# A change to a kernel

A Trainium2 kernel in raw Bass for eight cores. Each change is traced through the code before it is run; then its result is given, and at the end why.

## The inputs

From the reference program:

~~~python
D_MODEL = 1024
BATCH = 8
SEQ = 2048
DEPTH = 2
DEC_BATCH = 32
DEC_SEQ = 4
PAST_LEN = 16384
N_A_LAYERS = DEPTH // 2
N_B_LAYERS = DEPTH - N_A_LAYERS
GLA_HEADS = 4
GLA_QK = D_MODEL // 2
GLA_V = D_MODEL
GLA_DK = GLA_QK // GLA_HEADS
GLA_DV = GLA_V // GLA_HEADS
GLA_RANK = 16
GLA_TAU = 16.0
GLA_CHUNK = 64
GLA_IN = 2 * GLA_QK + GLA_V + GLA_RANK + GLA_V
GLA_NORM_EPS = 1e-6
DIL_HEADS = 16
DIL_HD = D_MODEL // DIL_HEADS
DIL_WINDOWS = (128, 512, 2048)
DIL_DILATIONS = (1, 4, 16)
N_GROUPS = len(DIL_WINDOWS)
MAX_WINDOW = max(DIL_WINDOWS)
DIL_SCALE = DIL_HD ** -0.5
ROPE_THETA = 10000.0
D_FF = 2816
FFN_RES = 0.5
ALPHA = (2 * DEPTH) ** 0.25
BETA = (8 * DEPTH) ** -0.25
LN_EPS = 1e-5
N_MOD = 9
def setup_inputs(seed: int = 0) -> dict:
    key = jax.random.key(seed)
    ks = iter(jax.random.split(key, 32))
    def nrm(shape, s):
        return jax.random.normal(next(ks), shape, jnp.float32) * s
    wb = min(MAX_WINDOW, PAST_LEN)
    return {
        'x_prompt': nrm((BATCH, SEQ, D_MODEL), 1.0),
        'x_sample': nrm((DEC_BATCH, DEC_SEQ, D_MODEL), 1.0),
        'state_gla': nrm((N_A_LAYERS, DEC_BATCH, GLA_HEADS, GLA_DK, GLA_DV), 1.0),
        'cache_k': nrm((DEC_BATCH, wb, DIL_HEADS, DIL_HD), 1.0),
        'cache_v': nrm((DEC_BATCH, wb, DIL_HEADS, DIL_HD), 1.0),
        'c_prompt': nrm((BATCH, D_MODEL), 1.0),
        'c_sample': nrm((DEC_BATCH, D_MODEL), 1.0),
        'w_ada': nrm((DEPTH, D_MODEL, N_MOD * D_MODEL), 0.01),
        'b_ada': nrm((DEPTH, N_MOD * D_MODEL), 0.01),
        'ln_g': 1.0 + nrm((DEPTH, 3, D_MODEL), 0.02),
        'ln_b': nrm((DEPTH, 3, D_MODEL), 0.02),
        'w_ffn1_up': nrm((DEPTH, D_MODEL, 2 * D_FF), D_MODEL ** -0.5),
        'w_ffn1_down': nrm((DEPTH, D_FF, D_MODEL), D_FF ** -0.5 * BETA),
        'w_ffn2_up': nrm((DEPTH, D_MODEL, 2 * D_FF), D_MODEL ** -0.5),
        'w_ffn2_down': nrm((DEPTH, D_FF, D_MODEL), D_FF ** -0.5 * BETA),
        'w_in_a': nrm((N_A_LAYERS, D_MODEL, GLA_IN), D_MODEL ** -0.5),
        'w_gate2_a': nrm((N_A_LAYERS, GLA_RANK, GLA_QK), GLA_RANK ** -0.5),
        'b_gate_a': nrm((N_A_LAYERS, GLA_QK), 0.1),
        'g_onorm_a': 1.0 + nrm((N_A_LAYERS, GLA_DV), 0.02),
        'w_out_a': nrm((N_A_LAYERS, GLA_V, D_MODEL), GLA_V ** -0.5 * BETA),
        'w_ada_kv': nrm((D_MODEL, 2 * D_MODEL), 0.01),
        'b_ada_kv': nrm((2 * D_MODEL,), 0.01),
        'w_kv': nrm((D_MODEL, 2 * DIL_HEADS * DIL_HD), D_MODEL ** -0.5),
        'w_q_b': nrm((N_B_LAYERS, D_MODEL, N_GROUPS * DIL_HEADS * DIL_HD), D_MODEL ** -0.5),
        'w_out_b': nrm((N_B_LAYERS, DIL_HEADS * DIL_HD, D_MODEL), (DIL_HEADS * DIL_HD) ** -0.5 * BETA),
    }
~~~

## The kernel

This version passes the check below. Parts that the changes do not touch are left out, as marked.

~~~python
import numpy as np
from contextlib import ExitStack
import concourse.bass as bass
import concourse.mybir as mybir
from concourse.bass_utils import run_bass_kernel_spmd
F32 = mybir.dt.float32
BF16 = mybir.dt.bfloat16
I8 = mybir.dt.int8
AF = mybir.ActivationFunctionType
ALU = mybir.AluOpType
AX = mybir.AxisListType
D = 1024
KC = 8
T = 2048
NSMP = 16
NT = T + NSMP
DFF = 2816
NJ = 22
ALPHA = (2 * 2) ** 0.25
LN_EPS = 1e-5
EPSP = LN_EPS / (ALPHA * ALPHA)
GLA_IN = 3088
BIG = 3.38e38
DKS = 128 ** -0.5
HALVES = [[(0, 512), (512, 512)], [(1024, 512), (1536, 512), (2048, 16)]]
TILES = [(0, 512), (512, 512), (1024, 512), (1536, 512), (2048, 16)]
VT_TILES = [(i * 128, 128) for i in range(16)] + [(2048, 16)]
LOS = [lo for lo, n in TILES]
FFN_LI = (0, 2, 3, 5)
GLA_LI = 1
ATT_LI = 4
def mk(ap, dims):
    return bass.AP(ap.tensor, ap.offset, [list(d) for d in dims])
def split_last(ap, a, b):
    d = list(ap.ap)
    st, c = d[-1]
    assert c == a * b
    return mk(ap, d[:-1] + [(st * b, a), (st, b)])
def bcast_last(ap, n):
    return mk(ap, list(ap.ap) + [(0, n)])
def cols(ap, c0, dims):
    v = ap[:, c0:c0 + 1]
    return mk(v, [v.ap[0]] + list(dims))
def by_token(ap, n):
    return mk(ap, list(ap.ap)[:-1] + [(1, 32), (32, 4), (128, 4)]) if n == 512 else ap
def tok_order(ap, n):
    return mk(ap, list(ap.ap)[:-1] + [(16, 32), (4, 4), (1, 4)]) if n == 512 else ap
UP = {}
RES = {}
LNT = {}
for f_ in range(4):
    for hi_, tiles_ in enumerate(HALVES):
        for j_ in range(NJ):
            for lo_, n_ in tiles_:
                UP[f_, hi_, j_, lo_] = len(UP)
for li_ in range(6):
    if li_ in FFN_LI:
        for tiles_ in HALVES:
            for c_ in range(KC):
                for lo_, n_ in tiles_:
                    RES[li_, lo_, c_] = len(RES)
    else:
        for lo_ in LOS:
            for c_ in range(KC):
                RES[li_, lo_, c_] = len(RES)
    for lo_ in LOS:
        LNT[li_, lo_] = len(LNT)
def xn_no(li, lo, c):
    return LNT[li, lo] * KC + c
QU = [(c_, g_, lo_, n_) for tiles_ in HALVES for c_ in range(KC) for g_ in range(3) for lo_, n_ in tiles_]
QN = {(c_, g_, lo_): i_ for i_, (c_, g_, lo_, n_) in enumerate(QU)}
NQ0 = KC * 3 * 2
NSTEP = KC * 4 * 2
NSET = 3 * NSTEP
NSU = 32
MOD = {}
for li_ in (0, 1, 2, "kv", 3):
    for lo_ in LOS[:4]:
        for k_ in range(KC):
            MOD[li_, lo_, k_] = len(MOD)
for k_ in range(KC):
    for lo_ in LOS[:2]:
        MOD["q", lo_, k_] = len(MOD)
for key_, los_ in (("q", LOS[2:4]), (5, LOS[2:4])):
    for lo_ in los_:
        for k_ in range(KC):
            MOD[key_, lo_, k_] = len(MOD)
SMOD = {key_: i_ for i_, key_ in enumerate((0, 1, 2, "kv", 3, "q", 5))}
def build_program():
    nc = bass.Bass("TRN2", target_bir_lowering=False)
    es = ExitStack()
    def din(name, shape, dt=F32):
        return nc.dram_tensor(name, list(shape), dt, kind="ExternalInput").ap()
    def dout(name, shape, dt=F32):
        return nc.dram_tensor(name, list(shape), dt, kind="ExternalOutput").ap()
# ... lines 96 to 126 left out
    kscr = nc.dram_tensor("kscr", [KC, 128, T], BF16, kind="Internal").ap()
    vscr = nc.dram_tensor("vscr", [NT, 1536], BF16, kind="Internal").ap()
    qscr = nc.dram_tensor("qscr", [KC, 4, 128, 1536], BF16, kind="Internal").ap()
    st_s = dout("st_s", [4, 128, 4, 256])
    def sb(name, shape, dt):
        return es.enter_context(nc.sbuf_tensor(name, list(shape), dt))[:]
    def ps(name, shape, dt):
        return es.enter_context(nc.psum_tensor(name, list(shape), dt))[:]
    def sem(name):
        return es.enter_context(nc.semaphore(name))
    def at(name, off, shape, dt):
        if off == 0:
            with nc.sbuf_tensor(name, list(shape), dt) as t:
                return t[:]
        with nc.sbuf_tensor("gap_" + name, [128, off], I8):
            with nc.sbuf_tensor(name, list(shape), dt) as t:
                return t[:]
# ... lines 144 to 153 left out
    qbd = sb("qbd", [128, KC, 4, 24], BF16)
    qs_t = mk(cin_sb, [cin_sb.ap[0], (16, 2), (1, 16)])
    psF = ps("psF", [128, 8, 512], F32)
    psB = psF[:, 7, :].bitcast(BF16)
# ... lines 158 to 167 left out
    d_wup = [sem("d_wup0"), sem("d_wup1"), sem("d_wup2")]
# ... lines 169 to 185 left out
    d_qz = [sem("d_qz0"), sem("d_qz1")]
    d_kt = [sem("d_kt0"), sem("d_kt1")]
    d_msk = sem("d_msk")
    d_ck = [sem("d_ck0"), sem("d_ck1")]
# ... lines 190 to 245 left out
    a_sq = sem("a_sq")
    v_ss = sem("v_ss")
    a_rs4 = sem("a_rs4")
    v_rs4 = sem("v_rs4")
    v_on = sem("v_on")
    p_ont = sem("p_ont")
    v_sr = sem("v_sr")
    v_vst1 = sem("v_vst1")
    p_kp = sem("p_kp")
    a_xb = sem("a_xb")
    p_sw = sem("p_sw")
    v_kt1 = sem("v_kt1")
    v_kt2 = sem("v_kt2")
    v_ko = sem("v_ko")
    a_kb = sem("a_kb")
    p_vp = sem("p_vp")
    a_vo = sem("a_vo")
    v_vb = sem("v_vb")
    p_qp = sem("p_qp")
    a_qxb = sem("a_qxb")
    p_qsw = sem("p_qsw")
    v_qt1 = sem("v_qt1")
    v_qt2 = sem("v_qt2")
    g_qo = sem("g_qo")
    v_qs = sem("v_qs")
    g_init = sem("g_init")
    p_s = sem("p_s")
    a_p = sem("a_p")
    v_mk = sem("v_mk")
    p_vv = sem("p_vv")
    a_nl = sem("a_nl")
    v_nm = sem("v_nm")
    p_ckt = sem("p_ckt")
    v_ckt = sem("v_ckt")
    p_cs = sem("p_cs")
    a_cp = sem("a_cp")
    v_cm = sem("v_cm")
    v_cg = sem("v_cg")
    p_co = sem("p_co")
    v_crd = sem("v_crd")
    v_co = sem("v_co")
    wada_buf = [at("wada%d" % i, i * 18432, [128, KC, 1152], BF16) for i in range(2)]
    f_h0 = at("f_h0", 0, [128, KC, 1024], BF16)
    f_h1 = at("f_h1", 0, [128, KC, 1040], BF16)
    f_g = at("f_g", 16640, [128, NJ, 1040], BF16)
    f_wdn = [at("f_wdn%d" % i, 62400 + i * 5632, [128, NJ, 128], BF16) for i in range(2)]
    f_wup = [at("f_wup%d" % i, 73664 + i * 4096, [128, 2, KC, 128], BF16) for i in range(3)]
    f_z = [at("f_z%d" % i, 85952 + i * 1024, [128, 512], BF16) for i in range(6)]
    f_sa = [at("f_sa%d" % i, 92096 + i * 2048, [128, 512], F32) for i in range(2)]
    f_mu, f_va, f_rs = {}, {}, {}
    for i, pair in enumerate(((0, 1024), (512, 1536))):
        for j, (nm, dct) in enumerate((("f_mu", f_mu), ("f_va", f_va), ("f_rs", f_rs))):
            dct[pair[0]] = dct[pair[1]] = at(nm + str(i), 96192 + (i * 3 + j) * 2048, [128, 512], F32)
# ... lines 299 to 333 left out
    k_vst = [at("k_vst%d" % i, 67840 + i * 3072, [128, KC, 192], BF16) for i in range(2)]
    k_wada = [at("k_wada%d" % i, 73984 + i * 6144, [128, KC, 384], BF16) for i in range(2)]
    k_xb = [at("k_xb%d" % i, 86272 + i * 1024, [128, 512], BF16) for i in range(2)]
    k_cos = at("k_cos", 88320, [128, NT], F32)
    k_sin = at("k_sin", 96576, [128, NT], F32)
    k_t1 = at("k_t1", 104832, [128, 512], F32)
    k_t2 = at("k_t2", 106880, [128, 512], F32)
    k_out = [at("k_out%d" % i, 108928 + i * 2048, [128, 512], F32) for i in range(2)]
    k_vout = at("k_vout", 113024, [128, 1024], F32)
    k_tmp16 = at("k_tmp16", 117120, [128, KC, 16], F32)
    q_h0 = f_h0
    q_h1 = at("q_h1", 16640, [128, KC, 1040], BF16)
    q_w = [at("q_w%d" % i, 113280 + i * 6144 if i < 2 else 33280 + (i - 2) * 6144, [128, KC, 384], BF16) for i in range(KC)]
    q_xb = [at("q_xb%d" % i, 70144 + i * 1024, [128, 512], BF16) for i in range(2)]
    q_t1 = [at("q_t1%d" % i, 72192 + i * 2048, [128, 512], F32) for i in range(2)]
    q_t2 = [at("q_t2%d" % i, 76288 + i * 2048, [128, 512], F32) for i in range(2)]
    q_st = [at("q_st%d" % i, 80384 + i * 1024, [128, 512], BF16) for i in range(4)]
    q_cs1 = at("q_cs1", 84480, [128, 2, 1040], F32)
    q_cs0 = at("q_cs0", 125568, [128, 2, 1024], F32)
    oT = {0: at("oT0", 0, [128, KC, 512], BF16), 512: at("oT1", 8192, [128, KC, 512], BF16),
          T: at("oTs", 16384, [128, KC, 16], BF16),
          1024: at("oT2", 16640, [128, KC, 512], BF16), 1536: at("oT3", 24832, [128, KC, 512], BF16)}
    t_msk = at("t_msk", 33280, [128, 1408], BF16)
    t_kt = [at("t_kt0", 133760, [128, T], BF16), at("t_kt1", 36096, [128, T], BF16)]
    t_v = [at("t_v0", 92800, [128, 3, 16, 192], BF16), at("t_v1", 40192, [128, 3, 16, 192], BF16)]
    t_nf = at("t_nf", 62208, [128, 512], F32)
    t_qz = [[at("t_qz0%d" % i, 125568 + i * 3072, [128, 3, 512], BF16) for i in range(2)],
            [at("t_qz1%d" % i, 66304 + i * 3072, [128, 3, 512], BF16) for i in range(2)]]
    t_P = [at("t_P%d" % i, 84480 + i * 2048, [128, 1024], BF16) for i in range(4)]
    c_kt = [at("c_kt%d" % i, 58624 + i * 1792, [128, 896], BF16) for i in range(2)]
    c_P = [at("c_P%d" % i, 81856 + i * 768, [128, 192], F32) for i in range(2)]
    c_pg = [at("c_pg%d" % i, 83392 + i * 128, [128, 8, 8], BF16) for i in range(2)]
    c_rd = at("c_rd", 83648, [128, 8], F32)
    c_k = [at("c_k%d" % i, 111232 + i * 7168, [128, 7, 256], BF16) for i in range(2)]
    c_v = [at("c_v%d" % i, 111232 + i * 7168 + 3584, [128, 7, 256], BF16) for i in range(2)]
    c_vn = at("c_vn", 131712, [16, KC, 128], BF16)
    o_w = at("o_w", 92800, [128, KC, 1024], BF16)
    o_mu = [at("o_mu%d" % i, 111232 + i * 6144, [128, 512], F32) for i in range(2)]
    o_va = [at("o_va%d" % i, 113280 + i * 6144, [128, 512], F32) for i in range(2)]
    o_rs = [at("o_rs%d" % i, 115328 + i * 6144, [128, 512], F32) for i in range(2)]
    o_t = [at("o_t%d" % i, 123520 + i * 2048, [128, 512], F32) for i in range(2)]
    o_tmp16 = at("o_tmp16", 127616, [128, KC, 16], F32)
    ADA1_END = 24
    wada1_w = [k_wada[i % 2] for i in range(ADA1_END)]
    def bank(b, n, p=128):
        return psF[0:p, b, 0:n]
    def ln_bufs(li, lo, n):
        if li in FFN_LI:
            return f_mu[lo][:, 0:n], f_va[lo][:, 0:n], f_rs[lo][:, 0:n], f_t
        if li == GLA_LI:
            return g_tf[3][:, 0:n], g_tf[4][:, 0:n], g_tf[5][:, 0:n], (g_tf[6], g_tf[7])
        p = (lo // 512) % 2
        return o_mu[p][:, 0:n], o_va[p][:, 0:n], o_rs[p][:, 0:n], o_t
    def z_bufs(li, i, lo, n):
        zb = g_z if li == GLA_LI else f_z
        zb, zq = zb[(i % 3) * 2], zb[(i % 3) * 2 + 1]
        return zb[:, 0:n], (zq[:, 0:n] if lo < T else zb[:, n:2 * n]), (None if lo < T else zb[:, 0:2 * n])
    def stat_banks(li, lo, n):
        if lo >= T:
            return psF[:, 6, 0:n], psF[:, 6, n:2 * n]
        p = (lo // 512) % 2 if li != GLA_LI else 0
        return psF[:, 2 * p, 0:n], psF[:, 2 * p + 1, 0:n]
    def y_bank(li, i, n):
        return psF[:, (2 if li == GLA_LI else 4) + i % 2, 0:n]
    def pe_stat(e, li, lo, n, c):
        i = RES[li, lo, c]
        zb, zq, both = z_bufs(li, i, lo, n)
        mu, e2 = stat_banks(li, lo, n)
        e.wait_ge(a_z, i + 1)
        if lo >= T:
            e.matmul(psF[:, 6, 0:2 * n], lhsT=ones_b, rhs=both, start=(c == 0), stop=(c == KC - 1)).then_inc(p_stat, 1)
            return
        e.matmul(mu, lhsT=ones_b, rhs=zb, start=(c == 0), stop=(c == KC - 1))
        e.matmul(e2, lhsT=ones_b, rhs=zq, start=(c == 0), stop=(c == KC - 1)).then_inc(p_stat, 1)
    def dve_res(e, li, lo, n, c, mod_t, g_oc):
        i = RES[li, lo, c]
        Y = y_bank(li, i, n)
# ... lines 411 to 421 left out
    def act_z(e, li, lo, n, c):
        i = RES[li, lo, c]
        zb, zq, _ = z_bufs(li, i, lo, n)
        xs = x[:, c, lo:lo + n]
        e.wait_ge(v_res, i + 1)
        if i >= 3:
            e.wait_ge(p_stat, i - 2)
        e.activation(out=zb, in_=xs, func=AF.Identity)
        e.activation(out=zq, in_=xs, func=AF.Square).then_inc(a_z, 1)
    def act_ln_stats(e, li, lo, n):
        L = LNT[li, lo]
        mu, va, rs, _ = ln_bufs(li, lo, n)
        mu_ps, e2_ps = stat_banks(li, lo, n)
        e.wait_ge(p_stat, RES[li, lo, KC - 1] + 1)
        e.activation(out=mu, in_=mu_ps, func=AF.Identity)
        e.activation(out=va, in_=mu_ps, func=AF.Square).then_inc(a_mu, 1)
        e.wait_ge(v_var, L + 1)
        e.activation(out=rs, in_=va, func=AF.Ln, bias=EPSP, scale=1.0).then_inc(a_sd, 1)
        e.wait_ge(a_sd, L + 1)
        e.activation(out=rs, in_=rs, func=AF.Exp, scale=-0.5).then_inc(a_rs, 1)
    def dve_ln_stats(e, li, lo, n):
        L = LNT[li, lo]
        mu, va, rs, _ = ln_bufs(li, lo, n)
        mu_ps, e2_ps = stat_banks(li, lo, n)
        e.wait_ge(a_mu, L + 1)
        e.tensor_tensor(out=va, in0=e2_ps, in1=va, op=ALU.subtract).then_inc(v_var, 1)
    def dve_ln_x(e, li, lo, n, c):
        i = xn_no(li, lo, c)
        mu, va, rs, tb = ln_bufs(li, lo, n)
        t1 = tb[i % 2][:, 0:n]
        xs = x[:, c, lo:lo + n]
        e.wait_ge(a_rs, LNT[li, lo] + 1)
        if i >= 2:
            e.wait_ge(a_xn, i - 1)
        e.tensor_tensor(out=t1, in0=xs, in1=mu, op=ALU.subtract).then_inc(v_t1, 1)
        e.wait_ge(v_t1, i + 1)
        e.tensor_tensor(out=t1, in0=t1, in1=rs, op=ALU.mult).then_inc(v_t2, 1)
    def act_ln_x(e, li, lo, n, c):
        i = xn_no(li, lo, c)
        tb = ln_bufs(li, lo, n)[3]
        e.wait_ge(v_t2, i + 1)
        xs, t = x[:, c, lo:lo + n], tb[i % 2][:, 0:n]
        if li == GLA_LI:
            xs, t = by_token(xs, n), tok_order(t, n)
        e.activation(out=xs, in_=t, func=AF.Identity, bias=lnp_sb[:, 1, li, c:c + 1],
                     scale=lnp_sb[:, 0, li, c:c + 1]).then_inc(a_xn, 1)
    def act_mod1(e, dst, lo, n, k, mod_t, sh_oc, sc_oc, li_before):
        if li_before is not None:
            e.wait_ge(a_xn, xn_no(li_before, lo, k) + 1)
        e.activation(out=dst[:, k, :], in_=x[:, k, lo:lo + n], func=AF.Identity, bias=mod_t[:, sh_oc + k, 0:1],
                     scale=mod_t[:, sc_oc + k, 0:1]).then_inc(a_mod, 1)
    def dve_mod1(e, dst, lo, n, k, mod_t, sh_oc, sc_oc, li_before):
        e.wait_ge(a_xn, xn_no(li_before, lo, k) + 1)
        e.tensor_scalar(out=dst[:, k, :], in0=x[:, k, lo:lo + n], scalar1=mod_t[:, sc_oc + k, 0:1], scalar2=mod_t[:, sh_oc + k, 0:1],
                        op0=ALU.mult, op1=ALU.add).then_inc(v_mod, 1)
    def act_mod(e, dst, lo, n, mod_t, sh_oc, sc_oc, li_before):
        for k in range(KC):
            act_mod1(e, dst, lo, n, k, mod_t, sh_oc, sc_oc, li_before)
    def dve_smod(e, dst, mod_t, sh_oc, sc_oc, key, tmp):
        i_ = x[:, :, T:NT]
        e.tensor_tensor(out=split_last(tmp, 4, 4), in0=split_last(i_, 4, 4), in1=bcast_last(mod_t[:, sc_oc:sc_oc + 8, 1:5], 4), op=ALU.mult).then_inc(v_smod, 1)
        e.wait_ge(v_smod, 2 * SMOD[key] + 1)
        e.tensor_tensor(out=split_last(dst, 4, 4), in0=split_last(tmp, 4, 4), in1=bcast_last(mod_t[:, sh_oc:sh_oc + 8, 1:5], 4), op=ALU.add).then_inc(v_smod, 1)
    def pe_wait_mod(e, key, lo):
        if key == 5 and lo < 1024:
            e.wait_ge(v_mod, KC * (lo // 512 + 1))
        elif lo < T:
            e.wait_ge(a_mod, MOD[key, lo, KC - 1] + 1)
        else:
            e.wait_ge(v_smod, 2 * SMOD[key] + 2)
    def sp_prologue(e):
        e.dma_start(out=x, in_=xin).then_inc(d_x, 16)
        e.dma_start(out=cin_sb, in_=cin).then_inc(d_cin, 16)
        e.dma_start(out=lnp_sb, in_=lnp).then_inc(d_const, 16)
        e.dma_start(out=bada_sb, in_=b_ada).then_inc(d_const, 16)
        e.dma_start(out=badakv_sb, in_=b_adakv).then_inc(d_const, 16)
    def pool_prologue(e):
        e.dma_start(out=cstb, in_=cstb_d).then_inc(d_cstb, 16)
        for i in range(10):
            if i >= 2:
                e.wait_ge(p_ada, i - 1)
            if i < 8:
                e.dma_start(out=wada_buf[i % 2], in_=w_ada[0, i]).then_inc(d_wada[i % 2], 16)
            else:
                e.dma_start(out=wada_buf[i % 2][:, :, 0:1024], in_=w_adakv[i - 8]).then_inc(d_wada[i % 2], 16)
    def act_prologue(e):
        e.wait_ge(d_cin, 16)
        e.activation(out=sct, in_=cin_sb, func=AF.Silu).then_inc(s_sct, 1)
    def pe_prologue(e):
        e.wait_ge(s_sct, 1)
        for i in range(10):
            e.wait_ge(d_wada[i % 2], 16 * (i // 2 + 1))
            nol, b, oc0 = (9, 0, i * 9) if i < 8 else (8, 2, (i - 8) * 8)
            for ol in range(nol):
                o = psF[:, b, (oc0 + ol) * 5:(oc0 + ol) * 5 + 5]
                for k in range(KC):
                    m = e.matmul(o, lhsT=wada_buf[i % 2][:, k, ol * 128:(ol + 1) * 128], rhs=sct[:, k, :], start=(k == 0), stop=(k == KC - 1))
            m.then_inc(p_ada, 1)
    def dve_derive(e, mo, s, n0):
        for i, coef in ((1, None), (4, None), (7, None), (2, 0.5 / ALPHA), (5, 1.0 / ALPHA), (8, 0.5 / ALPHA)):
            v = mo[:, i * 8:(i + 1) * 8, :]
            if i == 1:
                e.wait_ge(s, n0)
            if coef is None:
                e.tensor_scalar_add(out=v, in0=v, scalar1=1.0).then_inc(s, 1)
            else:
                e.tensor_scalar(out=v, in0=v, scalar1=1.0, scalar2=coef, op0=ALU.add, op1=ALU.mult).then_inc(s, 1)
    def dve_prologue(e):
        e.wait_ge(d_const, 48)
        e.wait_ge(p_ada, 8)
        pv = mk(psF[:, 0, 0:360], [psF[:, 0, 0:360].ap[0], (5, 72), (1, 5)])
        e.tensor_tensor(out=mods[:, 0], in0=pv, in1=bcast_last(bada_sb[:, 0, :], 5), op=ALU.add).then_inc(v_mods, 1)
        dve_derive(e, mods[:, 0], v_mods, 1)
        e.wait_ge(p_ada, 10)
        pv = mk(psF[:, 2, 0:80], [psF[:, 2, 0:80].ap[0], (5, 16), (1, 5)])
        e.tensor_tensor(out=modkv, in0=pv, in1=bcast_last(badakv_sb, 5), op=ALU.add).then_inc(v_modkv, 1)
        e.wait_ge(v_modkv, 1)
        v = modkv[:, 8:16, :]
        e.tensor_scalar_add(out=v, in0=v, scalar1=1.0).then_inc(v_modkv, 1)
    def ffn_mods(f):
        sh, sc, g = (0, 8, 16) if f % 2 == 0 else (48, 56, 64)
        return mods[:, f // 2], sh, sc, g
    def wup_no(f, hi, j):
        return (f * 2 + hi) * NJ + j
    def wdn_no(f, hi, c):
        return (f * 2 + hi) * KC + c
    def pool_ffn(e, f):
        for hi in range(2):
            for j in range(NJ):
                i = wup_no(f, hi, j)
                if hi == 0:
                    pool_ffn_enter(e, f, j)
                if i >= 3 and (hi > 0 or j >= 3):
                    pf, ph, pj = (f, hi, j - 3) if j >= 3 else (f, hi - 1, j - 3 + NJ)
                    e.wait_ge(p_upu, UP[pf, ph, pj, HALVES[ph][-1][0]] + 1)
                e.dma_start(out=f_wup[i % 3], in_=w_up[f, j]).then_inc(d_wup[i % 3], 16)
            for c in range(KC):
                i = wdn_no(f, hi, c)
                if c >= 2 or hi > 0:
                    ph, pc = (hi, c - 2) if c >= 2 else (hi - 1, c - 2 + KC)
                    e.wait_ge(p_y, RES[FFN_LI[f], HALVES[ph][-1][0], pc] + 1)
                e.dma_start(out=f_wdn[i % 2], in_=w_dn[f, c]).then_inc(d_wdn[i % 2], 16)
    def pool_ffn_enter(e, f, j):
        if f == 1 and j == 0:
            e.wait_ge(p_ont, 20)
        elif f == 2 and j == 0:
            e.wait_ge(p_vp, 17)
            e.wait_ge(p_sw, 40)
            for s, n in ((d_kscr[0], 16), (d_kscr[1], 16), (d_vscr[0], 9), (d_vscr[1], 8)):
                e.wait_ge(s, 16 * n)
        elif f == 3 and j == 0:
            for i in range(4):
                e.wait_ge(d_qst[i], 16 * 24)
        elif f == 3 and j == 2:
            e.wait_ge(v_co, 2 * NSU)
            e.wait_ge(v_nm, NSTEP)
    def pe_ffn(e, f):
        li = FFN_LI[f]
        for hi, tiles in enumerate(HALVES):
            h0 = tiles[0][0]
            f_h = (f_h0, f_h1)[hi]
            for j in range(NJ):
                w = wup_no(f, hi, j)
                wt = f_wup[w % 3]
                e.wait_ge(d_wup[w % 3], 16 * (w // 3 + 1))
                for lo, n in tiles:
                    u = UP[f, hi, j, lo]
                    if j == 0:
                        pe_wait_mod(e, li, lo)
                        if hi == 1 and lo == 1024:
                            e.wait_ge(a_mu, LNT[li, 512] + 1)
                            e.wait_ge(v_var, LNT[li, 512] + 1)
                        if hi == 0 and lo == 0 and f == 0:
                            e.wait_ge(v_modkv, 2)
                        if hi == 0 and lo == 0 and f > 0:
                            pe_ffn_enter(e, f)
                    if u >= 2:
                        e.wait_ge(a_silu, u - 1)
# ... lines 600 to 610 left out
            for c in range(KC):
                w = wdn_no(f, hi, c)
                e.wait_ge(d_wdn[w % 2], 16 * (w // 2 + 1))
                for lo, n in tiles:
                    i = RES[li, lo, c]
                    Y = y_bank(li, i, n)
# ... lines 617 to 638 left out
    def ln_left(li):
        los = LOS[2:] if li in FFN_LI else LOS[3:]
        return [(li, lo, 512 if lo < T else 16, c) for lo in los for c in range(KC)]
# ... lines 642 to 644 left out
        before = {0: None, 1: GLA_LI, 2: 2, 3: ATT_LI}[f]
# ... lines 646 to 722 left out
    def gt(ti):
        lo, n = TILES[ti]
        return lo, n, (4 if lo >= T else 128)
# ... lines 726 to 831 left out
    def pe_chunk(e, ti, ck):
# ... lines 833 to 836 left out
        S_ = g_sbf[g % 2]
# ... lines 838 to 857 left out
        else:
            e.wait_ge(v_ginit, 3)
        o_ps = mk(psF[0:nt, 4, :], [psF[0:nt, 4, :].ap[0], (256, 4), (1, 256)])
        for h in range(4):
            e.matmul(o_ps[:, h, :], lhsT=A_[0:nt, h, 0:nt], rhs=g_v[0:nt, ck, h * 256:(h + 1) * 256], start=True, stop=False)
# ... lines 863 to 867 left out
        else:
            e.wait_ge(v_s, 4 * g)
        u_ps = mk(psF[:, 2, :], [psF[:, 2, :].ap[0], (256, 4), (1, 256)])
        for h in range(4):
            m = e.matmul(u_ps[:, h, :], lhsT=K_[0:nt, h, :], rhs=g_v[0:nt, ck, h * 256:(h + 1) * 256], start=True, stop=True)
# ... lines 873 to 877 left out
    def act_gla(e):
        li = GLA_LI
        for ti in range(5):
# ... lines 881 to 885 left out
            for h in range(4):
# ... lines 887 to 902 left out
                cl = ctok
                src_ = mk(tq[:, cl - 1:cl], [tq[:, cl - 1:cl].ap[0], (cl, 4)])
                if ti > 0 and h == 0:
                    e.wait_ge(v_s, 16 * ti)
                e.wait_ge(a_tq, gh + 1)
                e.activation(out=g_el[:, h, :], in_=src_, func=AF.Identity).then_inc(a_el, 1)
            for ck in range(4):
                e.wait_ge(p_v, 4 * ti + ck + 1)
                vp = mk(psF[0:ctok, 0, :], [psF[0:ctok, 0, :].ap[0], (1, 1024)])
                e.activation(out=g_v[0:ctok, ck, :], in_=vp, func=AF.Identity).then_inc(a_v, 1)
            for c in range(KC):
# ... lines 914 to 926 left out
    def act_chunk(e, ti, ck):
        lo, n, nt = gt(ti)
        g = 4 * ti + ck
        e.wait_ge(p_kt, g + 1)
        pb = mk(psB[0:nt, 0:512], [psB[0:nt, 0:512].ap[0], (128, 4), (1, 128)])
        e.activation(out=g_kt[g % 2][0:nt], in_=pb, func=AF.Identity).then_inc(a_kt, 1)
        for h in range(4):
# ... lines 934 to 944 left out
        e.wait_ge(p_o, g + 1)
        o_ps = mk(psF[0:nt, 4, :], [psF[0:nt, 4, :].ap[0], (256, 4), (1, 256)])
        sqv = g_sq[0:nt]
        if g > 0:
# ... lines 949 to 984 left out
    def dve_chunk(e, ti, ck):
# ... lines 986 to 990 left out
        if g >= 2:
            e.wait_ge(p_o, g - 1)
        cm = mk(causal_f[0:nt, 0:nt], [causal_f[0:nt, 0:nt].ap[0], (0, 4), (1, nt)])
        e.tensor_tensor(out=g_at[g % 2][0:nt, :, 0:nt], in0=mk(atp, [atp.ap[0], (128, 4), (1, nt)]), in1=cm, op=ALU.mult).then_inc(v_at, 1)
        u_ps = mk(psF[:, 2, :], [psF[:, 2, :].ap[0], (256, 4), (1, 256)])
        e.wait_ge(p_u, g + 1)
        for h in range(4):
# ... lines 998 to 1003 left out
        e.reciprocal(out=g_rs4[0:nt, :], in_=g_rs4[0:nt, :]).then_inc(v_rs4, 1)
        o_ps = mk(psF[0:nt, 4, :], [psF[0:nt, 4, :].ap[0], (256, 4), (1, 256)])
        e.wait_ge(v_rs4, g + 1)
        if g >= 2:
# ... lines 1008 to 1010 left out
        m.then_inc(v_on, 1)
        pbv = mk(psB[:, 0:1], [psB[:, 0:1].ap[0], (128, KC), (1, nt)])
        srv = g_sr[:, :, cs]
        e.wait_ge(p_ont, g + 1)
        e.tensor_tensor(out=srv, in0=pbv, in1=srv, op=ALU.mult).then_inc(v_sr, 1)
    KV_UNITS = [(c, lo, n) for c in range(KC) for lo, n in TILES]
    KST = {(c, lo): i for i, (c, lo) in enumerate((c, lo) for c in range(KC) for lo in LOS[:4])}
    def pool_kv(e):
        e.wait_ge(p_y, RES[2, T, KC - 1] + 1)
        e.dma_start(out=k_w, in_=w_kv_d).then_inc(d_wkv, 16)
        for i in range(ADA1_END):
            if i >= 2:
                e.wait_ge(p_ada1, i - 1)
            pc, sp_ = divmod(i, 3)
            e.dma_start(out=wada1_w[i], in_=w_ada[1, pc][:, :, sp_ * 384:(sp_ + 1) * 384]).then_inc(d_wada1[i % 2], 16)
    def sp_kv(e):
# ... lines 1027 to 1029 left out
        for u in range(40):
            if u > 0:
                sp_kv_store(e, u - 1)
            if u % 2 == 1 and u // 2 < 17:
# ... lines 1034 to 1037 left out
                e.wait_ge(v_vb, vi + 1)
                e.dma_start(out=vscr_rows(lo, nt), in_=mk(k_vst[vi % 2][0:nt], [k_vst[vi % 2][0:nt].ap[0], (1, 1536)])).then_inc(d_vscr[vi % 2], 16)
        sp_kv_store(e, 39)
    def vscr_rows(lo, nt):
        if nt < 128:
            return vscr[lo:lo + nt, :]
        return bass.AP(vscr.tensor, int(vscr.offset) + (lo // 512 * 512 + lo // 128 % 4) * 1536, [[4 * 1536, 4], [16 * 1536, 32], [1, 1536]])
    def sp_kv_store(e, u):
        c, lo, n = KV_UNITS[u]
        e.wait_ge(v_ko, u + 1)
        e.dma_start(out=k_fm[:, c, lo:lo + n], in_=k_out[u % 2][:, 0:n]).then_inc(d_kout[u % 2], 16)
        if lo < T:
            i = KST[c, lo]
            e.wait_ge(a_kb, u + 1)
            e.dma_start(out=kscr[c, :, lo:lo + n], in_=k_st[i % 2]).then_inc(d_kscr[i % 2], 16)
# ... lines 1053 to 1075 left out
    def pe_kv_swap(e, u):
        c, lo, n = KV_UNITS[u]
        e.wait_ge(a_xb, u + 1)
        if u >= 2:
            e.wait_ge(v_kt2, u - 1)
        e.matmul(bank(4 + u % 2, n), lhsT=pswap_b, rhs=k_xb[u % 2][:, 0:n], start=True, stop=True).then_inc(p_sw, 1)
    def pe_kv_v(e, vi):
        lo, nt = VT_TILES[vi]
        if vi == 0:
            for lo_ in LOS:
                pe_wait_mod(e, "kv", lo_)
        else:
            e.wait_ge(a_vo, vi)
            e.wait_ge(v_vb, vi)
        for hf in range(2):
            for k in range(KC):
                m = e.matmul(psF[0:nt, 2 + hf, :], lhsT=k_h[:, k, lo:lo + nt], rhs=k_w[:, k, 1024 + hf * 512:1024 + (hf + 1) * 512], start=(k == 0), stop=(k == KC - 1))
        m.then_inc(p_vp, 1)
    def act_kv(e):
        for lo, n in TILES[:4]:
            act_mod(e, k_h[:, :, lo:lo + n], lo, n, modkv, 0, 8, 2)
        for u, (c, lo, n) in enumerate(KV_UNITS):
# ... lines 1098 to 1103 left out
            if u % 2 == 1 and u // 2 < 17:
# ... lines 1105 to 1107 left out
                if vi > 0:
                    e.wait_ge(d_vout, 16 * vi)
                vp = mk(psF[0:nt, 2, :], [psF[0:nt, 2, :].ap[0], (1, 1024)])
                e.activation(out=k_vout[0:nt, :], in_=vp, func=AF.Identity).then_inc(a_vo, 1)
        act_kv_kb(e, 39)
    def act_kv_kb(e, u):
        c, lo, n = KV_UNITS[u]
        kb = ks_all[:, c, :]
        e.wait_ge(v_ko, u + 1)
        if lo < T:
            i = KST[c, lo]
            kb = k_st[i % 2]
            if i >= 2:
                e.wait_ge(d_kscr[i % 2], 16 * (i // 2))
        e.activation(out=tok_order(kb, n), in_=by_token(k_out[u % 2][:, 0:n], n), func=AF.Identity).then_inc(a_kb, 1)
    def dve_kv(e):
# ... lines 1124 to 1128 left out
        for u in range(40):
            if u > 0:
                dve_kv_rope(e, u - 1)
            if u == ADA1_END:
                e.wait_ge(p_ada1, ADA1_END)
                pv = mk(psF[:, 6, 0:360], [psF[:, 6, 0:360].ap[0], (5, 72), (1, 5)])
                e.tensor_tensor(out=mods[:, 1], in0=pv, in1=bcast_last(bada_sb[:, 1, :], 5), op=ALU.add).then_inc(v_mod1, 1)
                dve_derive(e, mods[:, 1], v_mod1, 1)
            if u % 2 == 1 and u // 2 < 17:
# ... lines 1138 to 1143 left out
                else:
                    e.wait_ge(v_vst1, 2)
                vp = mk(psF[0:nt, 2, :], [psF[0:nt, 2, :].ap[0], (128, KC), (64, 2), (1, 64)])
                vo = k_vst[vi % 2][0:nt]
                e.tensor_copy(out=mk(vo, [vo.ap[0], (192, KC), (128, 2), (1, 64)]), in_=vp).then_inc(v_vb, 1)
        dve_kv_rope(e, 39)
    def dve_kv_rope(e, u):
# ... lines 1151 to 1163 left out
    def pool_q(e):
        e.memset(qbd, 0.0).then_inc(g_init, 1)
        for c in range(KC):
            if c == 0:
# ... lines 1168 to 1171 left out
            e.dma_start(out=q_w[c], in_=w_q_d[c]).then_inc(d_wq[c], 16)
        for u, (c, g, lo, n) in enumerate(QU):
            if u == QN[5, 0, 1024]:
                e.wait_ge(p_qp, QN[2, 2, T] + 1)
                e.dma_start(out=t_msk, in_=msk_d).then_inc(d_msk, 16)
                e.wait_ge(g_qo, QST[5, 0, 1024])
                pool_att_init(e, 0)
                e.wait_ge(g_init, 3)
            if lo < T:
                i = QST[c, g, lo]
# ... lines 1182 to 1188 left out
    QST = {(c, g, lo): i for i, (c, g, lo) in enumerate((c, g, lo) for c, g, lo, n in QU if lo < T)}
    def sp_q(e):
# ... lines 1191 to 1194 left out
        for i in range(2):
            e.dma_start(out=q_cs1[:, i, :], in_=ropet[i][:, 1024:NT]).then_inc(d_cs[1], 16)
        for u, (c, g, lo, n) in enumerate(QU):
            if u == NQ0 + 12:
                sp_att_first(e)
# ... lines 1200 to 1203 left out
    QBANK = (4, 5, 7)
    def pe_q(e):
        for u, (c, g, lo, n) in enumerate(QU):
            first = lo in (0, 1024)
            if g == 0:
# ... lines 1209 to 1220 left out
            if u > 0:
                pe_q_swap(e, u - 1)
        pe_q_swap(e, len(QU) - 1)
    def pe_q_swap(e, u):
        n = QU[u][3]
        e.wait_ge(a_qxb, u + 1)
        if u >= 2:
            e.wait_ge(v_qt2, u - 1)
        elif u == 0:
            e.wait_ge(a_mu, LNT[3, 1024] + 1)
            e.wait_ge(v_var, LNT[3, 1024] + 1)
        e.matmul(bank(u % 2, n), lhsT=pswap_b, rhs=q_xb[u % 2][:, 0:n], start=True, stop=True).then_inc(p_qsw, 1)
    def act_q(e):
        left = ln_left(3)
        for u, (c, g, lo, n) in enumerate(QU):
            e.wait_ge(p_qp, u + 1)
            if u >= 2:
                e.wait_ge(p_qsw, u - 1)
            e.activation(out=q_xb[u % 2][:, 0:n], in_=bank(QBANK[u % 3], n), func=AF.Identity).then_inc(a_qxb, 1)
            if u % 2 == 0 and u > 0 and left:
                li, lo_, n_, c_ = left.pop(0)
                act_ln_x(e, li, lo_, n_, c_)
                if lo_ < T:
                    act_mod1(e, q_h1[:, :, lo_ - 1024:lo_ - 1024 + n_], lo_, n_, c_, mods[:, 1], 24, 32, li)
    def dve_q(e):
        left = ln_left(3)
        for u, (c, g, lo, n) in enumerate(QU):
            if u == 0:
                e.wait_ge(d_cs[0], 32)
# ... lines 1250 to 1254 left out
            if u % 2 == 1 and left:
                dve_ln_x(e, *left.pop(0))
                if not left:
                    e.wait_ge(a_xn, xn_no(3, T, KC - 1) + 1)
                    dve_smod(e, q_h1[:, :, 1024:1040], mods[:, 1], 24, 32, "q", tmp16)
        dve_q_t2(e, len(QU) - 1)
    def q_cs(u, i):
        c, g, lo, n = QU[u]
        return q_cs0[:, i, lo:lo + n] if u < NQ0 else q_cs1[:, i, lo - 1024:lo - 1024 + n]
    def q_t(u, i):
        c, g, lo, n = QU[u]
        return (q_t1, q_t2)[i][QST[c, g, lo] % 2] if lo < T else qs_t[:, i, :]
    def dve_q_t1(e, u):
        c, g, lo, n = QU[u]
        e.wait_ge(a_qxb, u + 1)
        if lo < T and QST[c, g, lo] >= 2:
            e.wait_ge(g_qo, QST[c, g, lo] - 1)
        elif lo >= T and u > NQ0 + 2:
            e.wait_ge(v_qs, 2 * (c * 3 + g))
        e.tensor_tensor(out=q_t(u, 0), in0=bank(QBANK[u % 3], n), in1=q_cs(u, 0), op=ALU.mult).then_inc(v_qt1, 1)
    def dve_q_t2(e, u):
        c, g, lo, n = QU[u]
        e.wait_ge(p_qsw, u + 1)
        e.tensor_tensor(out=q_t(u, 1), in0=bank(u % 2, n), in1=q_cs(u, 1), op=ALU.mult).then_inc(v_qt2, 1)
        if lo >= T:
            e.wait_ge(v_qt1, u + 1)
            e.wait_ge(v_qt2, u + 1)
            if c == 0 and g == 0:
                e.wait_ge(g_init, 1)
            for hh in range(2):
                r = slice(hh * 64, hh * 64 + 64)
                e.tensor_tensor(out=qbd[r, c, :, hh * 12 + g * 4:hh * 12 + g * 4 + 4], in0=split_last(qs_t[r, 0, :], 4, 4), in1=split_last(qs_t[r, 1, :], 4, 4), op=ALU.add).then_inc(v_qs, 1)
    def att_step(st):
        return st // 8, st // 2 % 4, st % 2
    def pool_att_init(e, par):
        if par == 0:
            e.wait_ge(v_qt1, NQ0)
            e.wait_ge(v_qt2, NQ0)
        else:
            e.wait_ge(p_qsw, len(QU))
        e.memset(t_qz[par][0][64:128], 0.0).then_inc(g_init, 1)
        e.memset(t_qz[par][1][0:64], 0.0).then_inc(g_init, 1)
    def pool_att(e):
        for j in range(16):
            s, q = j // 4, j % 4
            if j == 0:
                e.wait_ge(p_qp, len(QU))
            if j >= 2:
                e.wait_ge(p_co, 2 * (j - 1))
            for cache, dst in ((cache_k, c_k[j % 2]), (cache_v, c_v[j % 2])):
                o = int(cache[s].offset) + q * 256
                for t in range(4):
                    src = bass.AP(cache.tensor, o + t * 1024, [[16 * 1024, 32], [512 * 1024, 3], [1, 256]])
                    e.dma_start(out=dst[t * 32:(t + 1) * 32, 0:3, :], in_=src).then_inc(d_ck[j % 2], 16)
                src = bass.AP(cache.tensor, o + 1536 * 1024, [[1024, 128], [128 * 1024, 4], [1, 256]])
                e.dma_start(out=dst[:, 3:7, :], in_=src).then_inc(d_ck[j % 2], 16)
        e.wait_ge(p_vv, 24 * 7)
        e.dma_start(out=o_w, in_=w_ob_d).then_inc(d_wob, 16)
    def sp_kvload(e, c, part):
        vt = t_v[c % 2]
        o = int(vscr.offset) + c * 192
        if part == 0:
            e.dma_start(out=t_kt[c % 2], in_=kscr[c]).then_inc(d_kt[c % 2], 16)
            e.dma_start(out=vt[:, 0, :, :], in_=bass.AP(vscr.tensor, o, [[1536, 128], [128 * 1536, 16], [1, 192]])).then_inc(d_vpm[c % 2], 16)
        elif part == 1:
            for r in range(4):
                src = bass.AP(vscr.tensor, o + r * 1536, [[4 * 1536, 128], [512 * 1536, 4], [1, 192]])
                e.dma_start(out=vt[:, 1, r * 4:(r + 1) * 4, :], in_=src).then_inc(d_vpm[c % 2], 16)
        else:
            e.dma_start(out=vt[:, 2, :, :], in_=bass.AP(vscr.tensor, o, [[16 * 1536, 128], [1536, 16], [1, 192]])).then_inc(d_vpm[c % 2], 16)
    def sp_qload(e, i):
        c, w = i // 4, i % 4
        for g in range(3):
            k = QST[c, g, w * 512]
            e.wait_ge(d_qst[k % 4], 16 * (k // 4 + 1))
        for hh in range(2):
            r = slice(hh * 64, hh * 64 + 64)
            dst = t_qz[i % 2][hh][r]
            e.dma_start(out=mk(dst, [dst.ap[0], (1, 1536)]), in_=qscr[c, w, r]).then_inc(d_qz[i % 2], 16)
    def sp_att_first(e):
        e.wait_ge(a_xn, xn_no(3, T, KC - 1) + 1)
        e.wait_ge(v_qt1, NQ0)
        e.wait_ge(v_qt2, NQ0)
        for part in range(3):
            sp_kvload(e, 0, part)
        sp_qload(e, 0)
        for hh in range(2):
            src = bass.AP(vscr.tensor, int(vscr.offset) + T * 1536 + hh * 128, [[1536, 16], [192, KC], [1, 64]])
            e.dma_start(out=c_vn[:, :, hh * 64:hh * 64 + 64], in_=src).then_inc(d_vn, 16)
    def sp_att(e):
        e.wait_ge(p_qsw, len(QU))
        for i in range(1, 32):
            if i >= 2:
                e.wait_ge(p_s, 6 * (i - 1))
            sp_qload(e, i)
            if i % 4 > 0 and i // 4 < 7:
                if i % 4 == 1 and i > 1:
                    e.wait_ge(p_vv, 24 * (i // 4))
                sp_kvload(e, i // 4 + 1, i % 4 - 1)
    def att_mms(st, j):
        c, w, hh = att_step(st)
        K = t_kt[c % 2]
        q0 = (32, 16)
        if j == 0:
            b = [(128, 256, 0, 4 * w, (0, 16)), (384, 128, 0, 4 * w + 3, (24, 8)), (512, 256, 0, 4 * w + 1, (8, 16)), (768, 256, 0, 4 * w + 2, (16, 16))]
            if w > 0:
                b.insert(0, (0, 128, 0, 4 * w - 1, (0, 8)))
            return [(o, n, g, t, cols(K, t * 128, [(1, 128)]), q[0], [q0, (1, q[1])]) for o, n, g, t, q in b]
        if j == 1:
            ws = (w, w - 1) if w > 0 else (w,)
            return [(i * 512 + s * 128, 128, 1, s * 4 + wk, cols(K, wk * 512 + s, [(4, 128)]), s * 128, [(1, 128)]) for i, wk in enumerate(ws) for s in range(4)]
        return [(r * 32, 32, 2, r % 4 * 4 + r // 4, cols(K, r % 4 * 4 + r // 4, [(16, 128)]), r * 32, [(1, 32)]) for r in range(16)]
    def att_cols(st, j):
        w = st // 2 % 4
        return (128 if w == 0 else 0, 1024) if j == 0 else (0, 512 if w == 0 or j == 2 else 1024)
    def slot(n, lo, hi):
        v = psF[:, 2 * (n % 2) + lo // 512, lo % 512:lo % 512 + 1]
        return mk(v, [v.ap[0], (1, hi - lo)])
    def pe_att(e):
        e.wait_ge(v_qt1, len(QU))
        e.wait_ge(v_qt2, len(QU))
        for n in range(NSET + 2):
            if n < NSET:
                pe_att_s(e, n)
            if n >= 2:
                m = n - 2
                pe_att_v(e, m)
                if m % 6 == 0:
                    pe_smp_t(e, m // 6)
                elif m % 6 == 2:
                    pe_smp_s(e, m // 6)
                elif m % 6 == 5:
                    pe_smp_v(e, m // 6)
    def pe_att_s(e, n):
        st, j = divmod(n, 3)
        c, w, hh = att_step(st)
        if st % 8 == 0 and j == 0:
            e.wait_ge(d_kt[c % 2], 16 * (c // 2 + 1))
        if hh == 0 and j == 0:
            i = st // 2
            e.wait_ge(d_qz[i % 2], 32 * (i // 2 + 1))
            if i < 2:
                e.wait_ge(g_init, 3 + 2 * i)
        if n >= 2:
            e.wait_ge(a_p, n - 1)
        Q = t_qz[st // 2 % 2][hh]
        for o, nn, g, t, kk, qc, dims in att_mms(st, j):
            m = e.matmul(slot(n, o, o + nn), lhsT=kk, rhs=cols(Q[:, g, :], qc, dims), start=True, stop=True)
        m.then_inc(p_s, 1)
    def pe_att_v(e, n):
        st, j = divmod(n, 3)
        c, w, hh = att_step(st)
        if st % 8 == 0 and j == 0:
            e.wait_ge(d_vpm[c % 2], 96 * (c // 2 + 1))
        if j == 0 and st >= 2:
            e.wait_ge(v_nm, st - 1)
        e.wait_ge(v_mk, n + 1)
        acc = psF[:, 4 + st % 2, :]
        P = t_P[n % 4]
        for i, (o, nn, g, t, kk, qc, dims) in enumerate(att_mms(st, j)):
            m = e.matmul(cols(acc, qc, dims), lhsT=t_v[c % 2][:, g, t, hh * 64:hh * 64 + 128], rhs=P[:, o:o + nn], start=(j == 0 and i == 0), stop=(j == 2 and i == 15), skip_group_check=True)
        m.then_inc(p_vv, 1)
    def act_att(e):
        for n in range(NSET + 3):
            if n < NSET:
                st, j = divmod(n, 3)
                e.wait_ge(p_s, n + 1)
                if n >= 4:
                    e.wait_ge(p_vv, n - 3)
                lo, hi = att_cols(st, j)
# ... lines 1425 to 1429 left out
    def heads(st):
        return (slice(0, 64), slice(64, 128)) if st % 2 == 0 else (slice(64, 128), slice(0, 64))
    def act_att_n(e, st):
        num, den = heads(st)
        nf = t_nf[num]
        e.wait_ge(p_vv, 3 * st + 3)
        if st >= 2:
            e.wait_ge(v_nm, st - 1)
        e.activation(out=nf, in_=psF[den, 4 + st % 2, :], func=AF.Ln).then_inc(a_nl, 1)
        e.wait_ge(a_nl, 2 * st + 1)
        e.activation(out=nf, in_=nf, func=AF.Exp, scale=-1.0).then_inc(a_nl, 1)
    def dve_att(e):
        e.wait_ge(d_msk, 16)
        for n in range(NSET + 3):
            if n < NSET:
                dve_att_m(e, n)
            if n % 3 == 2 and n >= 5:
                dve_att_n(e, (n - 5) // 3)
            if n % 6 == 3 and n < NSET:
                dve_smp_k(e, n // 6)
            if n % 6 == 5:
# ... lines 1451 to 1453 left out
    def dve_att_m(e, n):
        st, j = divmod(n, 3)
        w = st // 2 % 4
        lo, hi = att_cols(st, j)
        P = t_P[n % 4]
# ... lines 1459 to 1462 left out
        elif j == 1:
            a = (hi - lo) // 512
            pv, mv = mk(P, [p0, (512, a), (128, 4), (1, 128)]), mk(t_msk[:, 1024:1025], [m0, (128, a), (0, 4), (1, 128)])
        else:
            pv, mv = mk(P, [p0, (32, 16), (1, 32)]), mk(t_msk[:, 1280 + 32 * w:1281 + 32 * w], [m0, (0, 16), (1, 32)])
        e.wait_ge(a_p, n + 1)
        e.tensor_tensor(out=pv, in0=pv, in1=mv, op=ALU.min).then_inc(v_mk, 1)
    def dve_att_n(e, st):
        c, w, hh = att_step(st)
        e.wait_ge(a_nl, 2 * st + 2)
        num = heads(st)[0]
        e.tensor_tensor(out=oT[w * 512][num, c, :], in0=psF[num, 4 + st % 2, :], in1=t_nf[num], op=ALU.mult).then_inc(v_nm, 1)
    def pe_smp_t(e, u):
        j = u // 2
        if u % 2 == 0:
            e.wait_ge(d_ck[j % 2], 160 * (j // 2 + 1))
        if u > 0:
            e.wait_ge(v_ckt, u)
        for tile in range(7):
            m = e.transpose(psB[:, tile * 128:(tile + 1) * 128], c_k[j % 2][:, tile, u % 2 * 128:u % 2 * 128 + 128], ident_b)
        m.then_inc(p_ckt, 1)
    def dve_smp_k(e, u):
        e.wait_ge(p_ckt, u + 1)
        if u >= 2:
            e.wait_ge(p_cs, u - 1)
        e.tensor_copy(out=c_kt[u % 2], in_=psB[:, 0:896]).then_inc(v_ckt, 1)
    def pe_smp_s(e, u):
        s, c = u // 8, u % 8
        if u == 0:
            e.wait_ge(v_qs, 48)
        e.wait_ge(v_ckt, u + 1)
        if u > 0:
            e.wait_ge(v_co, 2 * u)
        q = qbd[:, c, s, :]
        for tile in range(7):
            e.matmul(psF[:, 6, tile * 24:tile * 24 + 24], lhsT=c_kt[u % 2][:, tile * 128:(tile + 1) * 128], rhs=q, start=True, stop=True)
        e.matmul(psF[0:16, 6, 168:192], lhsT=ks_all[:, c, :], rhs=q, start=True, stop=True).then_inc(p_cs, 1)
    def act_smp(e, u):
        e.wait_ge(p_cs, u + 1)
        if u >= 2:
            e.wait_ge(v_cg, u - 1)
        elif u == 0:
            for d in d_qst:
                e.wait_ge(d, 16 * 24)
        e.activation(out=c_P[u % 2], in_=psF[:, 6, 0:192], func=AF.Exp, scale=0.125).then_inc(a_cp, 1)
    def dve_smp_m(e, u):
        s = u // 8
        P = c_P[u % 2]
        e.wait_ge(a_cp, u + 1)
        e.tensor_tensor(out=P, in0=P, in1=masks_b[:, s * 192:(s + 1) * 192], op=ALU.min).then_inc(v_cm, 1)
        e.wait_ge(v_cm, u + 1)
        if u >= 2:
            e.wait_ge(p_co, u - 1)
        with nc.allow_low_precision(reason="3-term fp32 sum rounded once to the bf16 matmul operand"):
            e.tensor_reduce(out=mk(c_pg[u % 2], [c_pg[u % 2].ap[0], (4, 16), (1, 4)]), in_=mk(P, [P.ap[0], (12, 16), (1, 4), (4, 3)]), axis=AX.X, op=ALU.add).then_inc(v_cg, 1)
    def pe_smp_v(e, u):
        c = u % 8
# ... lines 1520 to 1530 left out
    def dve_smp_o(e, u):
        s, c = u // 8, u % 8
        e.wait_ge(p_co, u + 1)
        if u > 0:
            e.wait_ge(v_co, 2 * u)
        e.reciprocal(out=c_rd, in_=psF[:, 6, 200:208]).then_inc(v_crd, 1)
        e.wait_ge(v_crd, u + 1)
        for hh in range(2):
            r = slice(hh * 64, hh * 64 + 64)
            e.tensor_tensor(out=oT[T][r, c, 4 * s:4 * s + 4], in0=psF[r, 6, 192 + hh * 4:196 + hh * 4], in1=c_rd[r, hh * 4:hh * 4 + 4], op=ALU.mult).then_inc(v_co, 1)
# ... lines 1541 to 1562 left out
    def act_out(e):
        li = ATT_LI
        for ti, (lo, n) in enumerate(TILES):
            for c in range(KC):
                act_z(e, li, lo, n, c)
                if 0 < ti < 4:
                    act_ln_x(e, li, LOS[ti - 1], 512, c)
            act_ln_stats(e, li, lo, n)
# ... lines 1571 to 1583 left out
    def sp_end(e):
        e.wait_ge(a_xn, xn_no(5, T, KC - 1) + 1)
        e.dma_start(out=y_fm, in_=x).then_inc(d_y, 16)
        e.wait_ge(d_y, 16)
        e.wait_ge(d_stp, 16)
        e.wait_ge(d_sout, 64)
        for s in d_kout:
            e.wait_ge(s, 16 * 20)
        e.wait_ge(d_vout, 16 * 17)
    block = es.enter_context(nc.Block())
    @block.tensor
    def pe_program(e):
        e.wait_ge(d_cstb, 16)
        pe_prologue(e)
        pe_ffn(e, 0)
        pe_gla(e)
        pe_ffn(e, 1)
        pe_kv(e)
        pe_ffn(e, 2)
        pe_q(e)
        pe_att(e)
        pe_out(e)
        pe_ffn(e, 3)
    @block.scalar
    def act_program(e):
        act_prologue(e)
        act_ffn(e, 0)
        act_gla(e)
        act_ffn(e, 1)
        act_kv(e)
        act_ffn(e, 2)
        act_q(e)
        act_att(e)
        act_out(e)
        act_ffn(e, 3)
    @block.vector
    def dve_program(e):
        dve_prologue(e)
        dve_ffn(e, 0)
        dve_gla(e)
        dve_ffn(e, 1)
        dve_kv(e)
        dve_ffn(e, 2)
        dve_q(e)
        dve_att(e)
        dve_out(e)
        dve_ffn(e, 3)
    @block.gpsimd
    def pool_program(e):
        pool_prologue(e)
        pool_ffn(e, 0)
        pool_gla(e)
        pool_ffn(e, 1)
        pool_kv(e)
        pool_ffn(e, 2)
        pool_q(e)
        pool_att(e)
        pool_ffn(e, 3)
    @block.sync
    def sp_program(e):
        sp_prologue(e)
        sp_gla(e)
        sp_kv(e)
        sp_q(e)
        sp_att(e)
        sp_end(e)
    es.close()
    return nc
def _order():
    c = np.arange(T)
    return c // 512 * 512 + 16 * (c % 32) + 4 * (c // 32 % 4) + c // 128 % 4
def _prep_inputs(inp):
# ... lines 1656 to 1736 left out
    pos = np.concatenate([np.arange(T), np.tile(16384 + np.arange(4), 4)]).astype(f)
# ... lines 1738 to 1766 left out
_NC_CACHE = {}
# ... lines 1768 to 1792 left out
~~~

## The check

Each version is built for the chip and then run in the instruction-level simulator with its race detector on. The run must end, and the outputs must be finite and agree with the reference within bounds. A version can fail by a data race, a semaphore race, a deadlock, NaN or inf, wrong values, a read of memory that it has not written, or a refusal by the build. The simulator fills memory that was never written with NaN and refuses most reads of bytes that still belong to an earlier tile.

## Change 1, to the kernel above

~~~diff
--- before.py
+++ after.py
@@ -269,6 +269,7 @@
     g_qo = sem("g_qo")
     v_qs = sem("v_qs")
     g_init = sem("g_init")
+    g_k2 = sem("g_k2")
     p_s = sem("p_s")
     a_p = sem("a_p")
     v_mk = sem("v_mk")
@@ -357,6 +358,7 @@
     t_kt = [at("t_kt0", 133760, [128, T], BF16), at("t_kt1", 36096, [128, T], BF16)]
     t_v = [at("t_v0", 92800, [128, 3, 16, 192], BF16), at("t_v1", 40192, [128, 3, 16, 192], BF16)]
     t_nf = at("t_nf", 62208, [128, 512], F32)
+    t_k2 = [at("t_k2%d" % i, 72448 + i * 4096, [128, T], BF16) for i in range(2)]
     t_qz = [[at("t_qz0%d" % i, 125568 + i * 3072, [128, 3, 512], BF16) for i in range(2)],
             [at("t_qz1%d" % i, 66304 + i * 3072, [128, 3, 512], BF16) for i in range(2)]]
     t_P = [at("t_P%d" % i, 84480 + i * 2048, [128, 1024], BF16) for i in range(4)]
@@ -570,6 +572,7 @@
             for s, n in ((d_kscr[0], 16), (d_kscr[1], 16), (d_vscr[0], 9), (d_vscr[1], 8)):
                 e.wait_ge(s, 16 * n)
         elif f == 3 and j == 0:
+            e.wait_ge(p_s, NSET)
             for i in range(4):
                 e.wait_ge(d_qst[i], 16 * 24)
         elif f == 3 and j == 2:
@@ -1294,9 +1297,24 @@
             e.wait_ge(p_qsw, len(QU))
         e.memset(t_qz[par][0][64:128], 0.0).then_inc(g_init, 1)
         e.memset(t_qz[par][1][0:64], 0.0).then_inc(g_init, 1)
+    def pool_att_k2(e, c):
+        if c == 0:
+            e.wait_ge(g_init, 5)
+        else:
+            e.wait_ge(g_k2, c)
+        e.wait_ge(d_kt[c % 2], 16 * (c // 2 + 1))
+        if c >= 2:
+            e.wait_ge(p_s, 24 * (c - 1))
+        t = t_kt[c % 2]
+        o = t_k2[c % 2]
+        e.tensor_copy(out=mk(o, [o.ap[0], (512, 4), (128, 4), (1, 128)]), in_=mk(t, [t.ap[0], (1, 4), (4, 4), (16, 128)])).then_inc(g_k2, 1)
     def pool_att(e):
+        e.wait_ge(p_qsw, len(QU))
+        pool_att_k2(e, 0)
         for j in range(16):
             s, q = j // 4, j % 4
+            if j % 2 == 0 and j > 0:
+                pool_att_k2(e, j // 2)
             if j == 0:
                 e.wait_ge(p_qp, len(QU))
             if j >= 2:
@@ -1363,7 +1381,7 @@
         if j == 1:
             ws = (w, w - 1) if w > 0 else (w,)
             return [(i * 512 + s * 128, 128, 1, s * 4 + wk, cols(K, wk * 512 + s, [(4, 128)]), s * 128, [(1, 128)]) for i, wk in enumerate(ws) for s in range(4)]
-        return [(r * 32, 32, 2, r % 4 * 4 + r // 4, cols(K, r % 4 * 4 + r // 4, [(16, 128)]), r * 32, [(1, 32)]) for r in range(16)]
+        return [(r * 32, 32, 2, r % 4 * 4 + r // 4, t_k2[c % 2][:, r * 128:(r + 1) * 128], r * 32, [(1, 32)]) for r in range(16)]
     def att_cols(st, j):
         w = st // 2 % 4
         return (128 if w == 0 else 0, 1024) if j == 0 else (0, 512 if w == 0 or j == 2 else 1024)
@@ -1395,6 +1413,8 @@
             e.wait_ge(d_qz[i % 2], 32 * (i // 2 + 1))
             if i < 2:
                 e.wait_ge(g_init, 3 + 2 * i)
+        if st % 8 == 0 and j == 2:
+            e.wait_ge(g_k2, c + 1)
         if n >= 2:
             e.wait_ge(a_p, n - 1)
         Q = t_qz[st // 2 % 2][hh]
~~~

### Trace

1. The hunks, in order.
 - `g_k2`: a new semaphore.
 - `t_k2[0]`, `t_k2[1]`: 4096 bytes per partition each, at 72448 and 76544.
 - `pool_ffn_enter`, f == 3, j == 0: adds a wait on `p_s` for `NSET`.
 - `pool_att_k2`: a Pool copy of `t_kt[c % 2]` into `t_k2[c % 2]`, with waits on `g_init`, `g_k2`, `d_kt` and `p_s`.
 - `pool_att`: waits `p_qsw`, makes copy 0 first, and makes copy j // 2 at even j > 0.
 - `att_mms` j == 2: the stationary operand now comes from `t_k2`.
 - `pe_att_s`: waits `g_k2` for c + 1 at the first j == 2 of each c.

2. Layout of the copy. Output element a*512 + b*128 + i receives input a + 4b + 16i. PE reads columns r*128 onward, so a = r // 4, b = r % 4, and the source column is r // 4 + 4*(r % 4) + 16i. The removed operand started at `r % 4 * 4 + r // 4` with step 16, which is the same. r = 0 gives 0, r = 5 gives 5, r = 6 gives 9 and r = 15 gives 15; the largest index is 15 + 16*127 = 2047. The tile is full and the values agree.

3. Legality. The copy is SBUF to SBUF in bf16 on Pool, with one partition dim and three free dims, all along the partition. PE reads a [128, 128] bf16 SBUF operand. Each core works on its own partitions. No PSUM operand is involved.

4. Is `t_k2` written before PE reads it, for every c? PE at n = 24c + 2 waits `g_k2 >= c + 1`; the copies are made in order 0 to 7, one increment each. `t_kt` is complete for the copy: `d_kt[c % 2]` reaches 16*(c // 2 + 1), one transfer per c on that parity. Closed for c = 0, 1 and 7 (j = 14 makes c = 7).

5. Reuse. Copy c >= 2 overwrites what c - 2 used. The last score set of c - 2 ends at n = 24(c - 1) - 1, so `p_s >= 24 * (c - 1)` covers it: c = 2 needs 24, c = 7 needs 144. Can SP refill `t_kt` while Pool reads it? The load of c + 2 happens at i = 4(c + 1) + 1 after `p_vv >= 24 * (c + 1)`; those PE sets include j == 2 of c, which waited for the copy. Closed.

6. Deadlock? Pool reaches copy c after j = 2c - 1, which waited for `p_co` of 4c - 4. That means sample unit 4c - 5, finished at m = 24c - 25 and PE trip n = 24c - 23, inside c - 1. Copy c then needs `p_s` of 24(c - 1), already met, and the K load that SP issues after `p_s` and `p_vv` of 24(c - 1). PE blocks only at n = 24c + 2. Cache load j = 2c then waits `p_co` of 4c - 2, unit 4c - 3, which belongs to m = 24c - 13. No cycle arises. For c = 0, `d_kt[0]` comes from `sp_att_first`, and `g_init` of 5 is already required by `pe_att_s` in the base; its producer `pool_att_init(e, 1)` is not in the printed text of `pool_att`, so it lies in the left-out part of `pool_q`, ahead of this point.

7. Whose bytes are under `t_k2`? `t_qz1` ends at 66304 + 6144 = 72448, exactly where `t_k2[0]` begins. `t_k2[0]` is 72448 to 76544, over `q_t1` (72192 to 76288) and the first 256 bytes of `q_t2[0]`. `t_k2[1]` is 76544 to 80640, over the rest of `q_t2` (ending at 80384) and, by 256 bytes, over `q_st[0]` (80384 to 81408). `c_P` starts at 81856 and is clear.

8. The `q_t1` and `q_t2` part. DVE writes them; the `g_qo` producer consumes them. `g_qo` follows Pool's naming, though its instruction is left out. In Pool program order that work is ahead of copy 0, which also waits for the later `g_init` of 5, and Pool's queue is strict FIFO per core on fixed partitions. The last unit uses `qs_t`, not these buffers. Closed on that reading.

9. The `q_st[0]` part. The `q_st` buffers are drained by DMA to `qscr`, counted by `d_qst[k % 4]`, as `sp_qload` shows. There are 96 stores, 24 per buffer; the last from `q_st[0]` is k = 92, which is (c, g, lo) = (7, 1, 1024), and finishes at `d_qst[0]` = 384. Question: does anything make copy 1 follow that read?
 - `pool_att_k2(1)` waits `g_k2 >= 1` and `d_kt[1] >= 16`; c < 2 skips the `p_s` wait.
 - `d_kt[1]` is raised by `sp_kvload(e, 1, 0)` at i = 1. Before it SP waits `p_qsw` for all units, then `sp_qload(1)` waits k = 1, 3, 5: `d_qst[1]` to 32 and `d_qst[3]` to 16. `sp_qload(0)` waited k = 0, 2, 4: `d_qst[0]` only to 32.
 - Pool in j = 0 and j = 1 waits `p_qp`; copy 1 comes ahead of the `p_co` wait of j = 2.
 - `p_qsw`, `p_qp` and `g_init` concern compute, not the stores.
 None of these reaches `d_qst[0]` = 384.

10. Could the SP queue supply the order, since store 92 is issued before the K load? The Trainium skill's DMA page says completion is not FIFO per issuing engine, and that a later transfer's semaphore says nothing sure about an earlier one's other engines. It does add that a later descriptor's completion on one engine implies earlier ones there finished reading; that holds per queue of an engine, while the tracked order is by semaphores. The base itself waits for 16 * 24 on every `d_qst` in `act_smp` before writing `c_P` over these buffers, and in `pool_ffn_enter`. Those waits are on ACT for u == 0 and on Pool much later; neither precedes copy 1. Parts of `pool_q` and `sp_q` are left out, and a final wait there would close this; the printed lines show none.

11. Later reuse. `f_wup[0]` (73664 to 77760) and `f_wup[1]` (to 81856) overlay `t_k2`; the new `p_s >= NSET` at f == 3 precedes both. `f_wdn[1]` (68032 to 73664) overlaps `t_k2[0]` and is loaded after that wait. Closed.

12. Weighing. Values, reuse between c, and progress all hold. The one open place is the last 256 bytes of `t_k2[1]`: Pool's copy 1 writes 80384 to 80640 with no printed wait for store 92's read of `q_st[0]`. In time the store is probably long done, so values would survive, but the order is missing. A data race is the expected first failure, with the hidden lines and the detector's view of a DMA queue as the doubt.

Verdict before the run: it fails with a data race (chance of passing: 27 in 100).

### Result

The version passed the check. It also gave the right result on a Trainium2 chip.

## Why change 1 passed

A near version failed with a data race:

~~~text
RaceCondition: Single-core race (core 0)
WRITE(f_wup0) without proper synchronization with prior op READ(t_k21) which is PE instruction #17148, but this WRITE is only synchronized with PE instructions through #17084. The current op is SDMA packets on SWDGE queue 0 (qPoolDynamic) engines 0,1,2,3,4,5,6,7,8,9,10,11,12,13,14,15 (#403 on engine 0).
Prior Instruction I-19834 :  PE Matmult out=[dt.float32@psF_set+1024:[[4096, 128], [1, 32]]] in=[dt.bfloat16@t_qz01_set+1024:[[1536, 128], [1, 32]], dt.bfloat16@t_k21_set:[[2048, 128], [1, 128]]] start_tensor_calc=True stop_tensor_calc=True tile_size=(128, 128) tile_position=(0, 0) 
[cut]
~~~

From that version to this one:

~~~diff
--- before.py
+++ after.py
@@ -573,4 +573,5 @@
                 e.wait_ge(s, 16 * n)
         elif f == 3 and j == 0:
+            e.wait_ge(p_s, NSET)
             for i in range(4):
                 e.wait_ge(d_qst[i], 16 * 24)
~~~

The tightest place is `t_k2[1]`, bytes 76544 to 80640. Its last 256 bytes lie in `q_st[0]`, whose last store is number 92. Copy 1 waits `e.wait_ge(d_kt[c % 2], 16 * (c // 2 + 1))`. That K load is issued in `sp_att`, after all of `sp_q`. If SP issues the `qscr` stores (likely, but those lines are left out), both transfers span 128 partitions and so use all 16 engines. By the DMA skill page, a completed later descriptor in one engine's queue means that earlier ones have finished reading, and store 92 only reads `q_st[0]`. No run isolates this pair.

At the far end, the next FFN loads `f_wup[0]` (73664 to 77760) over both `t_k2` buffers. The near version lacked `e.wait_ge(p_s, NSET)`, and its message names `WRITE(f_wup0)` against a PE read of `t_k21`. Without that line, the printed Pool wait that reaches furthest into PE is `e.wait_ge(p_co, 2 * (j - 1))` at j = 15. It covers sample unit 27, issued just after value set 167, the set that `e.wait_ge(p_vv, 24 * 7)` covers. Both come in the trip of score set 169, while c = 7 reads `t_k2[1]` in sets 170 to 191. `NSET` is 192, so the added wait covers every score matmul. The rule comes from the message: a write must be ordered after the last read.

The trace in hindsight. Step 10 went wrong. It recalled that "a later descriptor's completion on one engine implies earlier ones there finished reading", then set this aside because "the tracked order is by semaphores", an assumption that nothing shown supports.

The access at risk is a store's read of `q_st[0]`, just the case that sentence covers. The K load `e.dma_start(out=t_kt[c % 2], in_=kscr[c])` has 128 partitions, so `d_kt[1]` at 16 counts all 16 engines. `sp_q(e)` stands before `sp_att(e)` in `sp_program`. The warning that completion is not FIFO has as its example a later transfer on fewer engines.

Step 9's last line is literally true, since none of the listed waits reaches `d_qst[0]` = 384. It is incomplete: it counted only that semaphore and did not ask whether `d_kt[1]` orders the read through the queue. Step 12's "the order is missing" and the predicted data race rest on this and were false. The `d_qst` waits in `act_smp` do not show that Pool needs the same; ACT's path there has no wait on `d_kt[1]`, and the K load behind `d_kt[0]` is issued in `sp_att_first`, before store 92. Step 11 was right about the line whose removal fails.

To carry over. When a new tile overlays a buffer still being stored by DMA, check whether the writer waits on a later transfer of the same queue that covers the same engines: by the DMA skill page that orders the store's read. Also check that the next user of the bytes waits for the last new read.
